# A change to a kernel

A Trainium2 kernel in Tile. Each change is traced through the code before it is run; then its result is given, and at the end why.

## The inputs

From the reference program:

~~~python
D_MODEL = 1024
BATCH = 1
SEQ = 512
DEPTH = 2
N_MIXERS = 2
N_A = (DEPTH + 1) // 2
N_B = DEPTH // 2
D_RNN = D_MODEL
LRU_BLOCKS = 16
LRU_BW = D_RNN // LRU_BLOCKS
LRU_CONV = 4
LRU_C = 8.0
RWKV_N = 64
RWKV_H = D_MODEL // RWKV_N
R_DECAY = 64
R_AAA = 64
R_GATE = 160
GN_EPS = 64e-5
D_FF = 3 * D_MODEL
FFN_CONV = 3
RMS_EPS = 1e-6
kernel_name = 'hybrid_rglru_rwkv7_convffn'
_drawn_inputs = setup_inputs
def setup_inputs(seed: int = 0) -> dict:
    key = jax.random.key(seed)
    ks = iter(jax.random.split(key, 48))
    f32 = jnp.float32
    nrm = lambda shape, scale: jax.random.normal(next(ks), shape, f32) * scale
    uni = lambda shape, lo, hi: jax.random.uniform(next(ks), shape, f32, lo, hi)
    d = D_MODEL
    u_a = uni((N_A, D_RNN), 0.9, 0.999)
    a_init = u_a ** (1.0 / LRU_C)
    return {
        'x': nrm((BATCH, SEQ, d), 1.0),
        'lru_norm': 1.0 + nrm((N_A, d), 0.02),
        'lru_w_in': nrm((N_A, d, 2 * D_RNN), d ** -0.5),
        'lru_b_in': nrm((N_A, 2 * D_RNN), 0.01),
        'lru_conv_w': nrm((N_A, LRU_CONV, D_RNN), LRU_CONV ** -0.5),
        'lru_conv_b': nrm((N_A, D_RNN), 0.01),
        'lru_gate_w': nrm((N_A, 2, LRU_BLOCKS, LRU_BW, LRU_BW), LRU_BW ** -0.5),
        'lru_gate_b': nrm((N_A, 2, LRU_BLOCKS, LRU_BW), 0.01),
        'lru_lambda': jnp.log(a_init) - jnp.log1p(-a_init),
        'lru_w_out': nrm((N_A, D_RNN, d), D_RNN ** -0.5),
        'lru_b_out': nrm((N_A, d), 0.01),
        'rwkv_norm': 1.0 + nrm((N_B, d), 0.02),
        'rwkv_mix': uni((N_B, 6, d), 0.0, 1.0),
        'rwkv_w_rkv': nrm((N_B, 3, d, d), d ** -0.5),
        'rwkv_w0': uni((N_B, d), -5.0, -1.0),
        'rwkv_w1': nrm((N_B, d, R_DECAY), d ** -0.5),
        'rwkv_w2': nrm((N_B, R_DECAY, d), 0.1 * R_DECAY ** -0.5),
        'rwkv_a0': nrm((N_B, d), 0.1),
        'rwkv_a1': nrm((N_B, d, R_AAA), d ** -0.5),
        'rwkv_a2': nrm((N_B, R_AAA, d), 0.1 * R_AAA ** -0.5),
        'rwkv_g1': nrm((N_B, d, R_GATE), d ** -0.5),
        'rwkv_g2': nrm((N_B, R_GATE, d), R_GATE ** -0.5),
        'rwkv_k_k': 0.85 + nrm((N_B, d), 0.05),
        'rwkv_k_a': 1.0 + nrm((N_B, d), 0.05),
        'rwkv_r_k': nrm((N_B, RWKV_H, RWKV_N), 0.1),
        'rwkv_ln_w': 1.0 + nrm((N_B, d), 0.02),
        'rwkv_ln_b': nrm((N_B, d), 0.01),
        'rwkv_w_out': nrm((N_B, d, d), d ** -0.5),
        'ffn_norm': 1.0 + nrm((DEPTH, d), 0.02),
        'ffn_w_up': nrm((DEPTH, d, 2 * D_FF), d ** -0.5),
        'ffn_conv_w': nrm((DEPTH, FFN_CONV, D_FF), FFN_CONV ** -0.5),
        'ffn_conv_b': nrm((DEPTH, D_FF), 0.01),
        'ffn_w_down': nrm((DEPTH, D_FF, d), D_FF ** -0.5),
        'final_norm': 1.0 + nrm((d,), 0.02),
    }
def setup_inputs(seed=0):
    import zlib
    import numpy as np
    out = dict(_drawn_inputs(seed))
    spreads = {}
    factors = {'lru_norm': 3.71,
     'lru_gate_b': 8.0,
     'lru_b_out': 16.467,
     'rwkv_norm': 3.418,
     'rwkv_w1': 8.0,
     'rwkv_w2': 8.0,
     'rwkv_a0': 2.97,
     'rwkv_a1': 3.14,
     'rwkv_a2': 3.123,
     'rwkv_k_k': 3.48,
     'rwkv_ln_w': 50.344,
     'rwkv_ln_b': 64.0,
     'ffn_conv_b': 28.751,
     'final_norm': 8.036,
     'ffn_norm': 8.0}
    for name, (base, spread) in spreads.items():
        noise = np.random.default_rng([zlib.crc32(name.encode()), seed]).standard_normal(out[name].shape)
        drawn = base * np.exp(spread * noise) if base else spread * noise
        out[name] = __import__('jax').numpy.asarray(drawn.astype(out[name].dtype))
    for name, factor in factors.items():
        out[name] = (out[name] * factor).astype(out[name].dtype)
    return out
~~~

## The kernel

This version passes the check below. Parts that the changes do not touch are left out, as marked.

~~~python
from contextlib import ExitStack
import concourse.bass as bass
import concourse.tile as tile
from concourse import mybir
from concourse.masks import make_identity
F32 = mybir.dt.float32
F32R = mybir.dt.float32r
AF = mybir.ActivationFunctionType
ALU = mybir.AluOpType
AX = mybir.AxisListType
PSUM = bass.MemoryType.PSUM
DRAM = bass.MemoryType.DRAM
NOSYNC = mybir.DependencyInfo(mybir.DependencyClass.NoSync, mybir.DependencyReason.DATA)
P = 128
D = 1024
T = 512
KB = D // P
DFF = 3072
FB = DFF // P
C = 64
NC = T // C
EPS = 1e-6
GN_EPS = 64e-5
DECAY_C = 0.6065306597126334
N4 = 24
WARM = 23
HALVES = range(2, 12)
PARAMS = [
    [("lru_b_in", 16), ("lru_conv_w", 32), ("lru_conv_b", 8),
     ("lru_gate_b", 16), ("lru_lambda", 8), ("lru_b_out", 8),
     ("rwkv_norm", 8), ("rwkv_w0", 8), ("rwkv_a0", 8), ("rwkv_k_k", 8), ("lru_norm", 8)],
    [("rwkv_mix", 48), ("rwkv_k_a", 8), ("rwkv_r_k", 8), ("rwkv_ln_w", 8),
     ("rwkv_ln_b", 8), ("ffn_norm", 16)],
# ... lines 34 to 59 left out
class Kernel:
    def __init__(self, ctx, tc, I, out):
        self.ctx, self.tc, self.nc, self.I, self.out = ctx, tc, tc.nc, I, out
    def mm3(self, ps, w, x, start, stop, more=False, pin=False):
        wh, wl = w
        xh, xl = x
        mm = lambda *a, **kw: self.nc.tensor.matmul(ps, *a, skip_group_check=more, **kw)
        first = mm(wh, xh, start=start, stop=False)
        if pin:
            self.tc.keep_in_program_order(first)
        mm(wh, xl, start=False, stop=False)
        mm(wl, xh, start=False, stop=stop)
    def push(self, task, lane=0):
        self.tasks[lane].append(task)
    def background(self, n, lane=0):
        tasks = self.tasks[lane]
        self.due[lane] += n
        while self.due[lane] >= 1:
            self.due[lane] -= 1
            while tasks and next(tasks[0], None) is None:
                tasks.pop(0)
    def need(self, what):
        while what not in self.done:
            self.background(1)
    def drain(self):
        for lane, tasks in enumerate(self.tasks):
            while tasks:
                self.background(1, lane)
        self.due = [0, 0, 0]
    def bank(self, name="ps"):
        return self.psum.tile([P, 512], F32, tag="bank", name=name, bufs=8)
    def b4(self, dt, shape, name):
        return self.xsp.tile([P] + list(shape), dt, tag="b4", name=name, bufs=N4)
    def pair(self, name):
        t = self.b4(F32R, (2, T), name)
        return t[:, 0], t[:, 1]
    def split(self, src, hi, lo, dve=False, pin=False):
        put = (self.nc.vector.tensor_copy if dve else self.nc.scalar.copy)(hi, src)
        if pin:
            self.tc.keep_in_program_order(put)
        self.pin(put)
        rest = self.nc.vector.tensor_tensor(lo, src, hi.bitcast(F32), ALU.subtract)
        self.pin(rest)
        return put, rest
    def pin(self, ins):
        return self.tc.keep_in_program_order(ins) if self.starting else ins
    def plan_weights(self):
        I = self.I
# ... lines 108 to 112 left out
        def add(w, r0, c0, k=2):
            plan.append((piece(w, r0, c0, k), k, False, None))
# ... lines 115 to 118 left out
        def ffn(l):
            up, dn = ("ffn_w_up", (l,)), ("ffn_w_down", (l,))
            def gu(n):
                self.quads[l, n] = len(plan)
                a = lambda i, j: piece(up, j * 512, (1 - i) * DFF + n * 256, 4)
                if n in HALVES:
                    for first, more in (((1, 1), (1, 0)), ((0, 0), None), ((0, 1), None), ((1, 0), (0, 0)), ((1, 1), None)):
                        plan.append((a(*first), 4, True, more and a(*more)))
                else:
                    for i, j in ((1, 0), (0, 0), (1, 1), (0, 1)):
                        plan.append((a(i, j), 4, False, None))
# ... lines 130 to 157 left out
    def weights_load(self, upto):
        while self.n_load < min(upto, len(self.plan)):
            i = self.n_load
            src, k, _, more = self.plan[i]
            if i in self.rounded:
                self.loaded[i] = self.b4(F32R, (k, D // k), f"wh{i}")
# ... lines 164 to 166 left out
            raw = self.b4(F32, (k, D // k), f"raw{i}")
            if i:
                self.nc.sync.dma_start(raw, src)
            else:
                for j in range(k):
                    self.nc.sync.dma_start(raw[:, j], src[:, j])
                    if j == 0:
                        self.nc.sync.dma_start(self.pv[:, 0:P], self.I["params"][:, 0:P])
            if more is not None:
                self.nc.gpsimd.dma_start(raw, more, accum_op=ALU.add)
            self.loaded[i] = raw
            self.n_load += 1
    def weights_split(self, upto, pin=False, between=None):
        while self.n_split < min(upto, len(self.plan)):
# ... lines 181 to 185 left out
            raw = self.loaded.pop(i)
            src, k, _, _ = self.plan[i]
            if i in self.rounded:
                lo = self.b4(F32R, (k, D // k), f"wl{i}")
                self.nc.scalar.mul(lo, raw.bitcast(F32), -1.0)
                self.nc.gpsimd.dma_start(lo, src, accum_op=ALU.add)
                self.splitted[i] = (raw, lo)
                self.n_split += 1
                continue
            hi = self.b4(F32R, (k, D // k), f"wh{i}")
            lo = self.b4(F32R, (k, D // k), f"wl{i}")
            for j in range(k) if i == 0 else [slice(0, k)]:
                put = self.split(raw[:, j], hi[:, j], lo[:, j], dve=i == 0 and j == 0, pin=pin)
# ... lines 199 to 203 left out
    def next_weights(self, ahead=2):
# ... lines 205 to 212 left out
        return self.splitted.pop(i)
    def project_gen(self, xs, evac, nob=4, kb=8, kc=2, join=2, early=None, x0=0, ahead=2):
        pss = [self.bank(f"acc{o}") for o in range(nob)]
        n = kb // kc
        for cs in [[c] for c in range(n - join)] + [list(range(max(n - join, 0), n))]:
            first = early and cs[0] == 0
            ws = [self.next_weights(1 if first else ahead) for _ in cs]
            if first:
                (wh, wl), = ws
                for part, (w, x) in enumerate(((wh, xs[0][0]), (wl, xs[0][0]), (wh, xs[0][1]))):
                    for o in range(nob):
                        ins = self.nc.tensor.matmul(pss[o], w[:, 0, o * P : (o + 1) * P], x, start=part == 0, stop=False)
                        self.tc.keep_in_program_order(ins)
                early()
                self.weights_split(2, pin=True)
            for o in range(nob):
                for c, (wh, wl) in zip(cs, ws):
                    for k in range(1 if first else 0, kc):
                        kk = c * kc + k
                        self.mm3(pss[o], (wh[:, k, o * P : (o + 1) * P], wl[:, k, o * P : (o + 1) * P]),
                                 xs[x0 + kk], kk == 0, kk == kb - 1)
# ... lines 234 to 245 left out
    def setup(self):
# ... lines 247 to 250 left out
        self.xsp = ctx.enter_context(tc.tile_pool(name="xsp", bufs=1))
        dram = ctx.enter_context(tc.tile_pool(name="dram", bufs=1, space=DRAM))
        self.xd = dram.tile([P, KB, T], F32, name="xd")
# ... lines 254 to 256 left out
        self.x = c.tile([P, KB, T], F32, tag="x", name="x", bufs=1)
# ... lines 258 to 261 left out
        nc.vector.memset(self.inv_d, 1.0 / D)
        self.mhalf = c.tile([P, 1], F32, name="mhalf")
        nc.scalar.mul(self.mhalf, self.inv_d, -0.5 * D)
# ... lines 265 to 271 left out
    def params_rest(self):
# ... lines 273 to 276 left out
        pin = self.tc.keep_in_program_order
        pin(nc.vector.tensor_scalar(self.om, self.vec("rwkv_mix", 0, 48), -1.0, 1.0, ALU.mult, ALU.add))
        pin(nc.vector.tensor_scalar(self.oka, self.vec("rwkv_k_a", 0, 8), -1.0, 1.0, ALU.mult, ALU.add))
        pin(nc.vector.tensor_scalar(self.nkk, self.vec("rwkv_k_k", 0, 8), -1.0, None, ALU.mult))
        yield 1
    def vec(self, name, i, n=1):
        c = self.col[name] + i
        return self.pv[:, c : c + n]
    def norm_begin(self):
        self.sqacc = self.xsp.tile([P, T], F32, tag="sq", name="sqacc", bufs=3)
    def scaled_block(self, cb, gain, room=None):
        nc = self.nc
        xb = self.x[:, cb, :]
        hi, lo = room or self.pair(f"xs{cb}")
        self.pin(nc.scalar.mul(hi, xb, gain))
        self.pin(nc.vector.scalar_tensor_tensor(lo, xb, gain, hi.bitcast(F32), ALU.mult, ALU.subtract))
        return hi, lo
    def norm_block(self, cb, gain, room=None):
        x = self.scaled_block(cb, gain, room)
        self.squares(cb)
        return x
    def squares(self, cb):
        nc, xb = self.nc, self.x[:, cb, :]
        if cb == 0:
            self.pin(nc.scalar.activation(self.sqacc, xb, AF.Square))
        else:
            sq = self.xsp.tile([P, T], F32, tag="sq", name="sq", bufs=3)
            self.pin(nc.scalar.activation(sq, xb, AF.Square))
            self.pin(nc.vector.tensor_tensor(self.sqacc, self.sqacc, sq, ALU.add))
    def norm_end(self, rbs):
        nc = self.nc
        ps = self.bank("ssq")
        for b in range(4):
            nc.tensor.matmul(ps[:, b : b + 1], self.sqacc[:, b * P : (b + 1) * P], self.inv_d, start=True, stop=True)
        ms = self.xsp.tile([P, 4], F32, tag="ms", name="ms", bufs=2)
        self.pin(nc.vector.tensor_scalar(ms, ps[:, :4], EPS, None, ALU.add))
        yield from self.inverse_root(ms, rbs)
    def inverse_root(self, ms, rbs):
        nc = self.nc
        rs = self.rs = self.xsp.tile([P, 4], F32, tag="rs", name="rs", bufs=2)
# ... lines 317 to 321 left out
        rb = self.xsp.tile([P, T], F32, tag="sq", name="rb", bufs=3)
        nc.scalar.copy(rb, pb)
        rbs.append(rb)
        yield 1
    def load_x(self):
        nc = self.nc
        xT = self.I["xT"]
        for cb in range(2):
            nc.scalar.dma_start(self.x[:, cb], xT[:, cb])
# ... lines 331 to 335 left out
        ps = self.bank("warm")
# ... lines 337 to 339 left out
        xs = []
        def block(cb):
            xs.append(self.scaled_block(cb, self.vec("lru_norm", cb)))
        return xs, block
    def lru(self):
        nc, tc, I = self.nc, self.tc, self.I
        xs, block = self.load_x()
        with tc.tile_pool(name="lru", bufs=1) as pool:
# ... lines 348 to 350 left out
            def blocks():
                for cb in range(2, KB):
                    block(cb)
                    yield 1
                for cb in range(KB):
                    self.squares(cb)
# ... lines 357 to 362 left out
            half = lambda e: slice(e * 64, e * 64 + 64)
# ... lines 364 to 368 left out
            def gate_weights():
                lam, bu = self.vec("lru_lambda", 0, 8), self.vec("lru_b_in", 8, 8)
                self.pin(nc.vector.tensor_scalar(nb, bu, -1.0, None, ALU.mult))
                y, s, s2 = (pool.tile([P, 8], F32, name=n) for n in ("spy", "sps", "sps2"))
                self.pin(nc.scalar.activation(y, lam, AF.Abs))
                nc.scalar.activation(y, y, AF.Exp, scale=-1.0)
                self.pin(nc.vector.tensor_scalar(s, y, 2.0, None, ALU.add))
# ... lines 376 to 390 left out
                self.pin(nc.vector.tensor_tensor(cb2, self.vec("lru_conv_w", 0, 8), self.vec("lru_conv_w", 8, 8), ALU.add))
# ... lines 392 to 396 left out
                for e in range(2):
                    self.pin(nc.scalar.copy(gbi[half(1 - e)], self.vec("lru_gate_b", 8, 8)[half(e)]))
                yield from self.params_rest()
                graw = self.b4(F32, (8, P), "graw")
                nc.sync.dma_start(graw, I["gates"])
                yield 1
                yield 1
                self.split(graw, gh, gl)
# ... lines 405 to 409 left out
            def taken(o, ps):
                held.append((o, ps))
                if o == 0:
                    self.need("squares")
                    self.weights_split(6)
                    next(root)
                    self.push(gate_weights())
                elif o == 2:
                    next(root)
                while rbs and held:
                    take(*held.pop(0))
# ... lines 421 to 425 left out
            def smooth(b):
                u = us.pop(b)
# ... lines 428 to 437 left out
            def gates(b):
# ... lines 439 to 441 left out
                xr, xh, xl = ready.pop(b)
                ps = [self.bank("pg") for _ in range(2)]
# ... lines 444 to 490 left out
            for g in range(2):
                self.project(xs, (lambda o, ps: take(4 + o, ps)) if g else taken, rate=1.2, join=2 if g else 1, early=None if g else lambda: block(1))
# ... lines 493 to 499 left out
            self.project(xs, branch, rate=1.9)
            self.push(gated(range(4), "th"))
            self.push(recur(range(4, 8), "gelu"))
            self.project(xs, lambda o, ps: branch(4 + o, ps), rate=1.9)
# ... lines 504 to 513 left out
    def ffn(self, l, xs, finish, after=None):
        nc, tc = self.nc, self.tc
        last = l == 1
        with tc.tile_pool(name=f"ffn{l}", bufs=1) as pool:
# ... lines 518 to 525 left out
            if last:
                xtok = pool.tile([P, 4, D], F32, name="xtok")
            def by_tokens():
                for b in range(4):
                    for h in range(2):
# ... lines 531 to 533 left out
                        nc.scalar.copy(xtok[:, b, h * 512 : (h + 1) * 512], ps)
                        yield 1
            def start(c):
                if c == 0:
                    norm.append(self.norm_end(rbs))
                    next(norm[0])
                elif c == 1:
                    next(norm[0])
# ... lines 542 to 545 left out
            sums = [pool.tile([P, 2, 4, H], F32R, tag="xt", name="xt", bufs=4) for _ in range(4)]
            gain = lambda b: self.vec("ffn_norm", l * 8 + b)
            def operands():
                n1, t2, t3, t4 = sums
                def parts(t, k, f):
                    nc.scalar.copy(t[:, 0, k], f)
# ... lines 552 to 565 left out
                    stt(d[:, 1], x2[:, H:], gain(4 + k), d[:, 0], ALU.mult, ALU.subtract)
                    parts(t3, k, d[:, 1])
                op = {i: [tuple(part[:, h] for part in xs[k + k0][:2]) for k in range(4)]
                      for i, k0, h in ((1, 0, slice(0, H)), (2, 4, slice(0, H)), (3, 4, slice(H, T)))}
                for i, v in ((5, n1), (6, t2), (7, t3), (4, t4)):
                    op[i] = [(v[:, 0, k], v[:, 1, k]) for k in range(4)]
                return op
            op = {}
            def moved():
                free = []
                for k in range(8):
                    for p, h in ((1, slice(0, H)),) if k < 4 else ((2, slice(0, H)), (3, slice(H, T))):
                        both = []
                        for part in xs[k][:2]:
                            if not free:
                                room = self.b4(F32R, (D,), "xm")
                                free.extend(room[:, 48 + i * H : 48 + (i + 1) * H] for i in range(3))
                            both.append(free.pop(0))
                            nc.scalar.copy(both[-1], part[:, h].bitcast(F32))
                        op[p][k % 4] = tuple(both)
                    if k % 2:
                        yield 1
            moving = moved()
            def behind(ins, prev):
                tc.add_manual_dep(ins.ins, prev.ins.name, NOSYNC, reason="order")
            def later(ins, n, p):
                if n in pairs and p in pairs[n].at:
                    behind(ins, pairs[n].at[p][1])
            def hidden(n):
                if last and n // 2 % 2:
                    if n == 2:
# ... lines 597 to 604 left out
            class Pair:
                def __init__(pair, n):
                    pair.n, pair.gp = n, gpads[n % 2]
                    pair.w, pair.bank, pair.s, pair.at, pair.bents, pair.puts = {}, {}, {}, {}, [], []
                def gate(pair, e):
# ... lines 610 to 617 left out
                    pair.bents.append(nc.scalar.activation(pair.ge[:, e], cv, AF.Gelu_apprx_tanh))
                def room(pair):
                    pair.hid = hidden(pair.n)
                    hids.extend((pair.hid[:, e, 0], pair.hid[:, e, 1]) for e in range(2))
            class Whole(Pair):
# ... lines 623 to 625 left out
                def product(pair, p):
                    hi, lo = self.next_weights()
                    k0 = int(p[1]) * 4
                    for e in range(2):
# ... lines 630 to 632 left out
                        for k in range(4):
                            c = slice(e * P, e * P + P)
                            self.mm3(ps, (hi[:, k, c], lo[:, k, c]), xs[k0 + k][:2], k0 + k == 0, k0 + k == 7)
# ... lines 636 to 638 left out
                        if p == "U1":
                            if not e:
                                pair.room()
# ... lines 642 to 645 left out
                            pair.puts.append(self.split(un, pair.hid[:, e, 0], pair.hid[:, e, 1])[0])
                        self.background(1)
            class Halves(Pair):
                order = ((1, 2, 6, 5, 7), (3, 4))
                def weights(pair, p):
                    i = quads[pair.n]
                    if p == 1:
                        self.weights_load(i + 4)
                        pair.f = dict(zip((5, 1, 2, 7), [self.loaded.pop(i + j) for j in range(4)]))
                    f = pair.f
                    if p == 6:
                        pair.sum = tt(f[1], f[5], f[1], ALU.add)
                        behind(pair.sum, pair.at[2][1])
                        f[6] = f[3] = f[1]
                    if p == 7:
                        self.weights_load(i + 5)
                        f[4] = self.loaded.pop(i + 4)
                    hi, lo = self.b4(F32R, (4, 256), f"hi{p}"), self.b4(F32R, (4, 256), f"lo{p}")
                    pair.at[p] = nc.scalar.copy(hi, f[p]), tt(lo, f[p], hi.bitcast(F32), ALU.subtract)
                    pair.w[p] = hi, lo
                    if p == 7:
                        for ins, prev in zip(pair.at[7], pair.first):
                            behind(ins, prev)
                    if p == 3:
                        for ins, prev in zip(pair.at[3], self.halved):
# ... lines 671 to 673 left out
                def product(pair, p):
                    name = {1: "A", 5: "F", 2: "D"}.get(p)
                    if name:
                        pair.bank[name] = two(self.bank("acc" + name))
                    ps = pair.bank[name or {3: "F"}.get(p, "A")]
                    hi, lo = pair.w.pop(p)
                    for e in range(2):
                        c = slice(e * P, e * P + P)
                        for k in range(4):
                            x = tuple(part[:, 0:H] for part in xs[k][:2]) if p == 1 and e == 0 and k < 2 else op[p][k]
                            self.mm3(ps[:, e], (hi[:, k, c], lo[:, k, c]), x, bool(name) and e + k == 0, e + k == 4, more=not name, pin=e + k == 0)
                        self.background(0.5)
                    s, bank, gp = pair.s, pair.bank, pair.gp
                    lo, hi = slice(0, H), slice(H, T)
                    alone = pair.n == 2
                    if p in (1, 6, 5 if alone else 7):
                        s[p] = two(t("s", 7))
                        copied = nc.scalar.copy(s[p], bank["F" if p == 5 else "A"])
                        if p == 6:
                            behind(copied, pair.at[7][0])
                        if p == 1:
                            pair.first = [copied]
                            behind(copied, pair.at[6][0])
# ... lines 697 to 702 left out
                    if p == 2:
                        pair.first.append(tt(s[1], s[1], bank["D"], ALU.add))
                        behind(pair.first[1], pair.at[6][1])
# ... lines 706 to 716 left out
                    if p == 4:
# ... lines 718 to 720 left out
                        pair.room()
                        for x, h in ((s[1], lo), (s[6], hi)):
                            tt(x, x, pair.ge[:, :, h], ALU.mult)
                            nc.scalar.copy(pair.hid[:, :, 0, h], x)
# ... lines 725 to 728 left out
            seq = [(n, p) for n in range(12) for part in kind(n).order for p in part]
            made, at, cap = [0], [0], [len(seq)]
# ... lines 731 to 737 left out
            def products(upto, more=2):
                while True:
                    n, p = seq[at[0]]
                    at[0] += 1
                    ahead(at[0] + more)
                    pairs[n].product(p)
                    if p == "G0" and n == 1:
                        self.weights_load(quads[n + 1] + 4)
                    if n == 0 and p in ("G0", "U0"):
                        start(int(p == "U0"))
                    if n == 1 and p == "G0":
                        op.update(operands())
                    if (n, p) in ((2, 6), (2, 7), (3, 3), (3, 4)):
                        next(moving)
                    if p == 5:
                        self.weights_split(quads[n] + 7)
                    if (n, p) == upto:
                        return
            held = []
            def release(ins):
                if held:
                    behind(ins, held[0])
            def down(g, b0, blocks, between=None):
                final = blocks == 8
                pieces = blocks // 2
                if last:
                    pss = [self.bank(f"acc{o}") for o in range(4)]
                    end = final and g == 1
                    for cs in [(i,) for i in range(pieces)] if between else [range(pieces)]:
                        ws = [self.next_weights() for _ in cs]
                        if final and cs[0] == 1:
                            self.weights_split(len(self.plan))
                        for b in range(4):
                            s = slice(b * P, (b + 1) * P)
                            for m in (slice(0, 256), slice(256, 512)) if end and b == 3 else (slice(0, 512),):
# ... lines 773 to 780 left out
                                if cs[-1] == pieces - 1:
                                    m = slice(g * 512 + m.start, g * 512 + m.stop)
# ... lines 783 to 787 left out
                else:
                    def ev(o, ps):
# ... lines 790 to 793 left out
                        if final:
                            if b >= 4:
                                behind(added, self.halved[1])
                            finish(b, room)
# ... lines 798 to 802 left out
            def room(b):
                if b % 2 == 0:
                    rooms.append(pool.tile([P, 2, 2, T], F32R, tag="xt", name="hx", bufs=4))
# ... lines 806 to 811 left out
            for n in range(3, 12):
# ... lines 813 to 815 left out
                ahead(at[0] + 2)
                if n < 11:
                    self.weights_load(quads[n + 1] + 2)
                def between():
# ... lines 820 to 823 left out
                    if n < 11:
                        ahead(at[0] + 3)
# ... lines 826 to 828 left out
                if n < 11:
                    down((n - 3) % 2, (n - 3) // 2 * 4, 4, between)
                    ahead(at[0] + 2)
# ... lines 832 to 836 left out
            if not last:
                after()
    def lora_weights(self):
        nc, I = self.nc, self.I
        self.lora = {}
        def scaled(t, raw, vec, i, n):
            v = vec[:, i * 8 : i * 8 + 8].unsqueeze(2).to_broadcast([P, KB, n])
            nc.vector.tensor_tensor(t, raw, v, ALU.mult)
        wa, gg2 = self.b4(F32, (KB, P), "waraw"), self.b4(F32, (KB, 32), "g2raw")
        nc.sync.dma_start(wa, I["lora"][:, :, 0:P])
        nc.sync.dma_start(gg2, I["lora"][:, :, 2 * P :])
        seconds = []
        for name in ("w2", "a2"):
            raw = self.b4(F32, (D,), "l2raw")
            for e in range(2):
                nc.sync.dma_start(raw[e * 64 : e * 64 + 64, :], I["rwkv_" + name][0])
            seconds.append(raw)
        yield 1
        mix = self.vec("rwkv_mix", 0, 48)
        for key, v in (("wa0", self.om), ("wa1", mix)):
            t = self.b4(F32, (KB, P), "lt")
            scaled(t[:, :, 0:64], wa[:, :, 0:64], v, 3, 64)
            scaled(t[:, :, 64:128], wa[:, :, 64:128], v, 4, 64)
            yield 1
            hi, lo = self.b4(F32R, (KB, P), key), self.b4(F32R, (KB, P), key)
            self.split(t, hi, lo)
            self.lora[key] = (hi, lo)
            yield 1
        g = self.b4(F32, (KB, P), "graw")
        nc.sync.dma_start(g, I["lora"][:, :, P : 2 * P])
        t = self.b4(F32, (KB, 64), "lt")
        scaled(t[:, :, 0:32], gg2, self.om, 5, 32)
        scaled(t[:, :, 32:64], gg2, mix, 5, 32)
        s = self.b4(F32R, (KB, 2, 64), "g2")
        self.split(t, s[:, :, 0], s[:, :, 1])
        self.lora["g2"] = s
        yield 1
        for key, v in (("g0", self.om), ("g1", mix)):
            t = self.b4(F32, (KB, P), "lt")
            scaled(t, g, v, 5, P)
            yield 1
            hi, lo = self.b4(F32R, (KB, P), key), self.b4(F32R, (KB, P), key)
            self.split(t, hi, lo)
            self.lora[key] = (hi, lo)
            yield 1
        self.second = []
        for raw in seconds:
            hi, lo = self.b4(F32R, (D,), "l2h"), self.b4(F32R, (D,), "l2l")
            self.split(raw, hi, lo)
            self.second.append((hi, lo))
            yield 1
    def rwkv(self):
        nc, tc = self.nc, self.tc
        x = self.x
        with tc.tile_pool(name="rbig", bufs=1) as big:
            big.tile([P, 32], F32, name="pad")
            PC = big.tile([P, KB, NC], F32, name="PC")
            selk = big.tile([P, KB, 32], F32, name="selk")
            early = [big.tile([P, 2, 2, T], F32R, tag=f"LT{i}", name=f"early{i}", bufs=1) for i in range(2)]
            again = lambda name, *shape, dt=F32: big.tile([P] + list(shape), dt, tag=name, name=name, bufs=1)
            self.LT, self.big = lambda i: again(f"LT{i}", 32, C), big
            with tc.tile_pool(name="rl", bufs=1) as pool:
                AR, BK = ([again(f"{part}{i}", 4, 4, 4 * C) for i in range(2)] for part in ("AR", "BK"))
                mk, mr = self.rwkv_lora_k(pool, AR, BK, early)
            LTs = {}
            with tc.tile_pool(name="rk", bufs=1) as pool:
                mv = self.rwkv_krv(pool, mk, mr, AR, BK, PC, selk, LTs)
            with tc.tile_pool(name="rch", bufs=1) as pool:
                return self.rwkv_chunks(pool, mv, AR, BK, PC, selk, LTs, again)
    def mix(self, i, cb, at=None, late=False, dve=(False, False)):
        nc, h = self.nc, self.x
        mt = self.xsp.tile([P, T], F32, tag="sq", name="mt", bufs=3)
        v = self.om[:, i * 8 + cb : i * 8 + cb + 1]
        if dve[0]:
            nc.vector.tensor_scalar(mt, h[:, cb, :], v, None, ALU.mult)
        else:
            m = nc.scalar.mul(mt, h[:, cb, :], v)
            if late:
                self.tc.keep_in_program_order(m)
        nc.vector.scalar_tensor_tensor(mt[:, 1:], h[:, cb, : T - 1], self.vec("rwkv_mix", i * 8 + cb), mt[:, 1:], ALU.mult, ALU.add)
        hi, lo = at or self.pair("mix")
        self.split(mt, hi, lo, dve[1])
        return hi, lo
    def mixes(self, i, out):
        for cb in range(len(out), KB):
            out.append(self.mix(i, cb, late=True, dve=(False, True) if i == 0 else (True, False)))
            yield 1
    @staticmethod
    def inner(t, b):
# ... lines 926 to 932 left out
    def rwkv_lora(self, xs):
# ... lines 934 to 936 left out
        w = lambda key, cb: (L[key][0][:, cb, :], L[key][1][:, cb, :])
        ps = {}
        self.mk, rbs = [], []
        norm = self.norm_end(rbs)
        def first(*keys):
            for key in keys:
                ps[key] = self.bank("l" + key)
            for cb in range(KB):
                for key in keys:
                    self.mm3(ps[key], w(key, cb), xs[cb], cb == 0, cb == KB - 1)
                if cb in (2, 4) and not rbs:
                    next(norm)
        def first_g2():
            ps["g2"] = self.bank("lg2")
            for cb in range(KB):
                xh, xl = xs[cb]
                nc.tensor.matmul(ps["g2"], L["g2"][:, cb].rearrange("p e n -> p (e n)"), xh, start=cb == 0, stop=cb == KB - 1)
            for cb in range(KB):
                nc.tensor.matmul(ps["g2"][0:64], L["g2"][:, cb, 0], xs[cb][1], start=False, stop=cb == KB - 1, skip_group_check=True)
        def mixes(n):
            for cb in range(len(self.mk), n):
                nc.vector.scalar_tensor_tensor(self.x[:, cb, :], self.x[:, cb, :], self.vec("rwkv_norm", cb), rbs[0], ALU.mult, ALU.mult)
                self.mk.append(self.mix(1, cb))
# ... lines 960 to 966 left out
    def rwkv_lora_k(self, pool, AR, BK, early):
        nc, I = self.nc, self.I
        (ps, rb), mk = self.first, self.mk
        def shifted(cur, old, name):
            f = pool.tile([P, T], F32, tag="lf", name=name, bufs=2)
            g = pool.tile([P, T + 1], F32, tag="lo", name=name, bufs=1)
# ... lines 973 to 980 left out
        nc.scalar.copy(ta[64:128, :], f[64:128, :])
        nc.vector.tensor_tensor(ta[0:64, :], f[64:128, :], ta[64:128, :].bitcast(F32), ALU.subtract)
        nc.scalar.copy(tw[0:64, :], f[0:64, :])
        nc.vector.tensor_tensor(tw[64:128, :], f[0:64, :], tw[0:64, :].bitcast(F32), ALU.subtract)
        nc.vector.scalar_tensor_tensor(self.x[:, 7, :], self.x[:, 7, :], self.vec("rwkv_norm", 7), rb, ALU.mult, ALU.mult)
        mk.append(self.mix(1, 7))
        def gate():
# ... lines 988 to 992 left out
            f3 = pool.tile([P, T + 1], F32, tag="lo", name="lf3", bufs=1)[0:32]
            nc.scalar.copy(f2, ps["g2"][64:128, :])
# ... lines 995 to 997 left out
            nc.scalar.copy(f3[:, 1:], f2[32:64, :])
# ... lines 999 to 1002 left out
        def second():
# ... lines 1004 to 1008 left out
            for _ in range(5):
                yield 1
            for b in range(KB):
                s = slice(b * P, (b + 1) * P)
# ... lines 1013 to 1027 left out
        def rest():
            for cb in range(4):
                v = early[cb // 2]
                mr.append(self.mix(0, cb, (v[:, cb % 2, 0], v[:, cb % 2, 1]), dve=(False, True)))
                yield 1
        self.push(rest())
        self.project(mk, lambda o, ps: nc.scalar.copy(self.outer(BK, o), self.bytok(ps)), rate=1.9, ahead=3)
        self.drain()
        return mk, mr
    def rwkv_krv(self, pool, mk, mr, AR, BK, PC, selk, LTs):
# ... lines 1038 to 1044 left out
        for e in range(2):
            hb = slice(e * 64, e * 64 + 64)
            for b in range(4):
                for part in (0, 32):
                    c = part + 2 * b + e
                    nc.gpsimd.memset(sel[hb, b, c : c + 1], 1.0)
            for b in range(KB):
                nc.gpsimd.tensor_copy(selk[hb, b, e : e + 1], self.vec("rwkv_r_k", b)[hb])
        backs = []
        def selection():
# ... lines 1055 to 1057 left out
            backs.append(self.b4(F32R, (4 * P,), "back")[0:40])
            nc.scalar.copy(backs[0], psb[0:40, :])
# ... lines 1060 to 1068 left out
        def prepare(g):
# ... lines 1070 to 1073 left out
            for j in range(4):
# ... lines 1075 to 1078 left out
                if j % 2 == 0:
                    two = self.b4(F32, (2, T), "sq")
# ... lines 1081 to 1088 left out
                sqs.append(sq)
# ... lines 1090 to 1096 left out
                else:
                    nc.scalar.copy(rr, pp[:, :, :, 1:])
# ... lines 1099 to 1101 left out
                nc.scalar.copy(PC[:, b, :], pad[:, :, C])
                yield 1
            ss = t("tmp", 1)
            copied = nc.scalar.copy(ss, ssq)
            yield 1
            pt = self.bank("sst")
            for c in range(4):
                nc.tensor.transpose(pt[:, c * P : (c + 1) * P], ss[:, c * P : (c + 1) * P], self.ident)
            pv = pt.rearrange("p (c j w) -> p c j w", c=4, w=32)[:, :, :, 0:2]
            nc.vector.tensor_scalar(n8[:, :, 0:8].rearrange("p c (j e) -> p c j e", e=2), pv, 1e-24, None, ALU.max)
            for part in (32, 0):
                last = nc.vector.reciprocal(n8[:, :, part : part + 8], n8[:, :, 0:8])
            tail.update(act=copied, dve=last)
            for _ in range(3 if g else 1):
                yield 1
            pr = self.bank("rec")
            for c in range(4):
                nc.tensor.transpose(pr[0:40, c * P : (c + 1) * P], n8[:, c, :], self.ident)
            rec = self.b4(F32R, (T,), "rec")[0:40]
            (nc.vector.tensor_copy if g else nc.scalar.copy)(rec, pr[0:40])
            nc.vector.tensor_tensor(rec[32:40], pr[32:40], rec[32:40].bitcast(F32), ALU.subtract)
            yield 1
            for j in range(4):
                b = g * 4 + j
                Lc = self.inner(AR, b)
                pb = self.bank("knb")
                nc.tensor.matmul(pb, backs[0][:, j * P : (j + 1) * P], rec, start=True, stop=True)
                nc.vector.scalar_tensor_tensor(Lc, Lc, self.nkk[:, b : b + 1], bytok(pb), ALU.mult, ALU.mult)
                if j == 3:
                    self.done.add(("prepare", g))
# ... lines 1132 to 1137 left out
        def trail(i, out, counts):
            gen = self.mixes(i, out)
            return lambda c: [next(gen, None) for _ in range(counts[c])]
        self.push(prepare(0))
        mv = []
        self.project(mk, lambda o, ps: nc.scalar.copy(self.outer(BK, 4 + o), bytok(ps)), after=trail(0, mr, (0, 0, 2, 2)), rate=1.2, ahead=3)
# ... lines 1144 to 1147 left out
        self.tasks[0].extend(self.tasks[1])
        self.tasks[1].clear()
        return mv
    def project_tokens(self, xs, evac):
        nc = self.nc
        pss = [self.bank(f"acc{o}").rearrange("p (e n) -> p e n", e=2) for o in range(2)]
        for c in range(2):
            wh, wl = self.next_weights(3)
            for b in range(4):
                s = slice(b * P, (b + 1) * P)
                ps = pss[b // 2][:, b % 2, :]
                for k in range(4):
                    kk = c * 4 + k
                    hh, hl = xs[kk]
# ... lines 1162 to 1168 left out
    def solve(self, H, AR, BK, LTs):
        nc = self.nc
        half = lambda i: slice(i * 64, i * 64 + 64)
        while ("prepare", H) not in self.done:
            yield 1
        O = self.b4(F32, (32, 32), "O")
# ... lines 1175 to 1177 left out
        else:
            D0 = self.b4(F32, (32, 32), "D0")
        by = lambda t, c, h: t.rearrange("p (c i h) t -> p c i h t", c=4, h=2)[:, c : c + 2, :, h, :]
        for c in range(0, 4, 2):
            pvs = [self.bank("aab").rearrange("p (c i t) -> p c i t", c=2, t=C) for _ in range(2)]
            for i in range(8):
                for q in range(2):
                    w = slice((1 + q) * C, (2 + q) * C)
# ... lines 1186 to 1190 left out
            for h in range(2):
                pv = pvs[h]
                nc.scalar.copy(by(D0, c, h), pv[:, :, :, 0:32])
                for e in range(2):
                    lo, hi = slice(e * 64, e * 64 + 32), slice(e * 64 + 32, e * 64 + 64)
                    nc.scalar.copy(by(D0, c, h)[hi], pv[hi, :, :, 32:64])
                    nc.scalar.copy(by(O, c, h)[lo], pv[lo, :, :, 32:64])
                yield 1
        if not H:
            A = self.b4(F32, (32, 32), "A")
        nc.vector.transpose(A, D0.rearrange("p u t -> p t u"))
        tmp = D0.rearrange("p u t -> p (u t)")
        X = self.b4(F32, (32, 32), "X")
# ... lines 1204 to 1216 left out
        xn = self.b4(F32, (32, 32), "XN")
        nc.vector.transpose(xn.rearrange("p u s -> p s u"), X.rearrange("p t s -> p s t"))
        yield 1
        for q in range(2):
            hi = slice(q * 64 + 32, q * 64 + 64)
# ... lines 1222 to 1227 left out
        m1 = self.b4(F32, (32, 32), "M1")
        lo = [slice(q * 64, q * 64 + 32) for q in range(2)]
        hi = [slice(q * 64 + 32, q * 64 + 64) for q in range(2)]
        bank = lambda name: self.bank(name).rearrange("p (u s) -> p u s", s=32)
        for g in range(2):
            us = slice(g * 16, g * 16 + 16)
            pvs = [bank("m1p") for _ in range(2)]
# ... lines 1235 to 1238 left out
            for q in range(2):
                nc.scalar.copy(m1[hi[q], us, :], pvs[q][hi[q]])
            yield 1
        for g in range(2):
            us = slice(g * 16, g * 16 + 16)
            pvs = [bank("ltp") for _ in range(2)]
# ... lines 1245 to 1248 left out
            for q in range(2):
                nc.scalar.copy(LT[lo[q], us, 32:64], pvs[q][lo[q]])
            yield 1
    def rwkv_chunks(self, pool, mv, AR, BK, PC, selk, LTs, again):
        nc, tc, I = self.nc, self.tc, self.I
        V = self.x.rearrange("p k t -> p (k t)").rearrange("p (c n) -> p c n", c=4)
        half = lambda i: slice(i * 64, i * 64 + 64)
        rts = pool.tile([P, 4, C], F32, name="rts")
        e1 = pool.tile([P, 2, 2, C], F32, name="e1")
        decay = pool.tile([P, KB, 2, NC], F32, name="decay")
        for h in range(2):
            for e in range(2):
                nc.scalar.copy(decay[half(e), :, h, :], PC[half(h)])
# ... lines 1262 to 1274 left out
        def tokens(g):
            n = g * 256
            return self.project_tokens(mv, lambda e, ps: nc.scalar.copy(V[:, 2 * e : 2 * e + 2, n : n + 256], ps))
# ... lines 1278 to 1335 left out
        def step(n, between):
            gs = groups(n)
            W, tok, uv = sets.pop(n)
            more = n < 2 * NC
# ... lines 1340 to 1492 left out
        def first_half():
# ... lines 1494 to 1500 left out
            xs = [ys[b] for b in range(4)]
# ... lines 1502 to 1559 left out
        xs = {}
# ... lines 1561 to 1567 left out
    def run(self):
# ... lines 1569 to 1571 left out
        xs = self.lru()
# ... lines 1573 to 1577 left out
        xs = self.rwkv()
        fgs = []
        def finish(b, n, xt, pool):
            if not fgs:
                fgs.append(pool.tile([P, 2, D], F32, tag="xt", name="fg", bufs=4)[:, 0])
                nc.gpsimd.dma_start(fgs[0], self.I["final_norm"].unsqueeze(0).to_broadcast([P, D]))
                fgs.append(pool.tile([P, 4, 6], F32, name="fss"))
            fg, ss = fgs[0], fgs[1][:, b]
            part = {0: 0, 512: 1, 768: 2}[n.start]
# ... lines 1587 to 1652 left out
~~~

## The check

Each version is built for the chip and then run in the instruction-level simulator with its race detector on. The run must end, and the outputs must be finite and agree with the reference within bounds. A version can fail by a data race, a semaphore race, a deadlock, NaN or inf, wrong values, a read of memory that it has not written, or a refusal by the build. The simulator fills memory that was never written with NaN and refuses most reads of bytes that still belong to an earlier tile. Tile gives a tile its slot at its first write; tiles of one tag take their slots in the order in which the code first writes them, while other ready work may be reordered; a deadlock over slots is found when the kernel is built.

## Change 1, to the kernel above

~~~diff
--- before.py
+++ after.py
@@ -22,7 +22,7 @@
 EPS = 1e-6
 GN_EPS = 64e-5
 DECAY_C = 0.6065306597126334
-N4 = 24
+N4, NF = 16, 8
 WARM = 23
 HALVES = range(2, 12)
 PARAMS = [
@@ -88,10 +88,10 @@
         self.due = [0, 0, 0]
     def bank(self, name="ps"):
         return self.psum.tile([P, 512], F32, tag="bank", name=name, bufs=8)
-    def b4(self, dt, shape, name):
-        return self.xsp.tile([P] + list(shape), dt, tag="b4", name=name, bufs=N4)
-    def pair(self, name):
-        t = self.b4(F32R, (2, T), name)
+    def b4(self, dt, shape, name, far=False):
+        return self.xsp.tile([P] + list(shape), dt, tag="c4" if far else "b4", name=name, bufs=NF if far else N4)
+    def pair(self, name, far=False):
+        t = self.b4(F32R, (2, T), name, far)
         return t[:, 0], t[:, 1]
     def split(self, src, hi, lo, dve=False, pin=False):
         put = (self.nc.vector.tensor_copy if dve else self.nc.scalar.copy)(hi, src)
@@ -287,7 +287,7 @@
     def scaled_block(self, cb, gain, room=None):
         nc = self.nc
         xb = self.x[:, cb, :]
-        hi, lo = room or self.pair(f"xs{cb}")
+        hi, lo = room or self.pair(f"xs{cb}", True)
         self.pin(nc.scalar.mul(hi, xb, gain))
         self.pin(nc.vector.scalar_tensor_tensor(lo, xb, gain, hi.bitcast(F32), ALU.mult, ALU.subtract))
         return hi, lo
@@ -571,21 +571,6 @@
                     op[i] = [(v[:, 0, k], v[:, 1, k]) for k in range(4)]
                 return op
             op = {}
-            def moved():
-                free = []
-                for k in range(8):
-                    for p, h in ((1, slice(0, H)),) if k < 4 else ((2, slice(0, H)), (3, slice(H, T))):
-                        both = []
-                        for part in xs[k][:2]:
-                            if not free:
-                                room = self.b4(F32R, (D,), "xm")
-                                free.extend(room[:, 48 + i * H : 48 + (i + 1) * H] for i in range(3))
-                            both.append(free.pop(0))
-                            nc.scalar.copy(both[-1], part[:, h].bitcast(F32))
-                        op[p][k % 4] = tuple(both)
-                    if k % 2:
-                        yield 1
-            moving = moved()
             def behind(ins, prev):
                 tc.add_manual_dep(ins.ins, prev.ins.name, NOSYNC, reason="order")
             def later(ins, n, p):
@@ -680,8 +665,7 @@
                     for e in range(2):
                         c = slice(e * P, e * P + P)
                         for k in range(4):
-                            x = tuple(part[:, 0:H] for part in xs[k][:2]) if p == 1 and e == 0 and k < 2 else op[p][k]
-                            self.mm3(ps[:, e], (hi[:, k, c], lo[:, k, c]), x, bool(name) and e + k == 0, e + k == 4, more=not name, pin=e + k == 0)
+                            self.mm3(ps[:, e], (hi[:, k, c], lo[:, k, c]), op[p][k], bool(name) and e + k == 0, e + k == 4, more=not name, pin=e + k == 0)
                         self.background(0.5)
                     s, bank, gp = pair.s, pair.bank, pair.gp
                     lo, hi = slice(0, H), slice(H, T)
@@ -747,8 +731,6 @@
                         start(int(p == "U0"))
                     if n == 1 and p == "G0":
                         op.update(operands())
-                    if (n, p) in ((2, 6), (2, 7), (3, 3), (3, 4)):
-                        next(moving)
                     if p == 5:
                         self.weights_split(quads[n] + 7)
                     if (n, p) == upto:
@@ -842,19 +824,19 @@
         def scaled(t, raw, vec, i, n):
             v = vec[:, i * 8 : i * 8 + 8].unsqueeze(2).to_broadcast([P, KB, n])
             nc.vector.tensor_tensor(t, raw, v, ALU.mult)
-        wa, gg2 = self.b4(F32, (KB, P), "waraw"), self.b4(F32, (KB, 32), "g2raw")
+        wa, gg2 = self.b4(F32, (KB, P), "waraw", True), self.b4(F32, (KB, 32), "g2raw", True)
         nc.sync.dma_start(wa, I["lora"][:, :, 0:P])
         nc.sync.dma_start(gg2, I["lora"][:, :, 2 * P :])
         seconds = []
         for name in ("w2", "a2"):
-            raw = self.b4(F32, (D,), "l2raw")
+            raw = self.b4(F32, (D,), "l2raw", True)
             for e in range(2):
                 nc.sync.dma_start(raw[e * 64 : e * 64 + 64, :], I["rwkv_" + name][0])
             seconds.append(raw)
         yield 1
         mix = self.vec("rwkv_mix", 0, 48)
         for key, v in (("wa0", self.om), ("wa1", mix)):
-            t = self.b4(F32, (KB, P), "lt")
+            t = self.b4(F32, (KB, P), "lt", True)
             scaled(t[:, :, 0:64], wa[:, :, 0:64], v, 3, 64)
             scaled(t[:, :, 64:128], wa[:, :, 64:128], v, 4, 64)
             yield 1
@@ -862,9 +844,9 @@
             self.split(t, hi, lo)
             self.lora[key] = (hi, lo)
             yield 1
-        g = self.b4(F32, (KB, P), "graw")
+        g = self.b4(F32, (KB, P), "graw", True)
         nc.sync.dma_start(g, I["lora"][:, :, P : 2 * P])
-        t = self.b4(F32, (KB, 64), "lt")
+        t = self.b4(F32, (KB, 64), "lt", True)
         scaled(t[:, :, 0:32], gg2, self.om, 5, 32)
         scaled(t[:, :, 32:64], gg2, mix, 5, 32)
         s = self.b4(F32R, (KB, 2, 64), "g2")
@@ -872,7 +854,7 @@
         self.lora["g2"] = s
         yield 1
         for key, v in (("g0", self.om), ("g1", mix)):
-            t = self.b4(F32, (KB, P), "lt")
+            t = self.b4(F32, (KB, P), "lt", True)
             scaled(t, g, v, 5, P)
             yield 1
             hi, lo = self.b4(F32R, (KB, P), key), self.b4(F32R, (KB, P), key)
@@ -914,7 +896,7 @@
             if late:
                 self.tc.keep_in_program_order(m)
         nc.vector.scalar_tensor_tensor(mt[:, 1:], h[:, cb, : T - 1], self.vec("rwkv_mix", i * 8 + cb), mt[:, 1:], ALU.mult, ALU.add)
-        hi, lo = at or self.pair("mix")
+        hi, lo = at or self.pair("mix", i > 0)
         self.split(mt, hi, lo, dve[1])
         return hi, lo
     def mixes(self, i, out):
~~~

### Trace

1. Diff in order.
 - `N4 = 24` becomes `N4, NF = 16, 8`: the tag "b4" shrinks to 16 slots and a new tag "c4" has 8.
 - `b4` and `pair` gain `far`, which selects "c4".
 - `scaled_block` without a `room` takes its pair from "c4".
 - `moved()` and `moving` go, with their "xm" tiles and the rewriting of `op[1]`, `op[2]`, `op[3]`.
 - `Halves.product` always reads `op[p][k]`.
 - The four `next(moving)` calls go.
 - In `lora_weights`, "waraw", "g2raw", two "l2raw", "graw" and five "lt" tiles move to "c4". Its hi and lo results stay in "b4".
 - `mix` without `at` puts i > 0 in "c4" and i == 0 in "b4".

2. Space and shapes. Both tags hold at most 4096 bytes per partition: (2, T) fp32 is 2·512·4, (KB, P) is 1024·4 and (D,) is 1024·4. 16 + 8 equals 24, so the total does not change, and no tile grew. Every operand stays in SBUF with its old dtype, so no engine rule is newly met.

3. Values in the FFN. Does `op` still hold every operand? `operands()` builds `op[i] = [tuple(part[:, h] for part in xs[k + k0][:2]) for k in range(4)]` for (1, 0, first half), (2, 4, first half) and (3, 4, second half). `moved()` wrote the same halves: k < 4 to p 1, and k ≥ 4 to p 2 and 3, at index k % 4. The removed special case for p == 1, e == 0, k < 2 read `xs[k]` over 0:H, which is `op[1][k]`. Entries 4 to 7 come from `sums` and do not change. `op.update(operands())` runs at n == 1, "G0", and the first Halves pair is n == 2. So the products get the same numbers from bytes already written.

4. Order removed with `moved()`. Its instructions were ScalarE copies; none of the printed `behind` calls names one of them. Tile's own dependencies cover the reads of `xs`, so no race follows. What changes is lifetime: all eight `xs` tiles now live from the end of the previous phase until the products of n == 11 read `op[1..3]`. Previously the `xs` tiles were replaced by 24 pieces at three per tile, again eight tiles, beside `xs[0]` and `xs[1]`, which the special case still read. The count is therefore no higher, with 8 in "c4" and 16 left for the rest.

5. LRU phase. `scaled_block` is used for cb 0 to 7, hence 8 "c4" tiles, exactly NF. They are read through the four input projections. The next users of `scaled_block` run after that code, so their first writes wait for releases that depend on nothing later. Weights use "b4" only, with 16 slots, as many as were left beside `xs` before. This closes on the two counts.

6. RWKV mixes. `mk` (i = 1) has 8 tiles, filling "c4". `mr` takes `early` for cb 0 to 3 through `at`, and later ones come from `pair("mix", False)` in "b4": 4 tiles. The index used for `mv`, and the call that fills it, are left out. If i is 2, `mv` needs 8 "c4" slots after `mk` is last read by `self.project(mk, ... after=trail(0, mr, (0, 0, 2, 2)))`. That is a handover from one set to the next and not a cycle.

7. `lora_weights`: temporaries. Ten "c4" tiles in code order: waraw, g2raw, l2raw, l2raw, lt, lt, graw, lt, lt, lt. The first two lt tiles are released by their own splits and waraw after wa1, so the set by itself fits 8. The two l2raw stay until the end. By itself this closes.

8. `lora_weights`: results. "b4" results live until the LoRA products: wa0 2, wa1 2, g2 1, g0 2, g1 2, and `second` 2 × 2 = 4. The sum is 13. With N4 = 16 only 3 slots are left for anything else of "b4". Before the change, 24 − 13 = 11 remained until `mk` tiles were written.

9. What needs "b4" meanwhile? `weights_split` needs raw, hi and lo for one piece: 3. But `project_gen` ends with `list(range(max(n - join, 0), n))`, and the default `join=2` gathers `ws` of two pieces before the first `mm3`. That is two hi and two lo, 4 tiles, with raws in front of them. 13 + 4 = 17 exceeds 16. If all 13 results are emitted before the last joined chunk of the down projection, the lo of the second piece waits for a slot. No LoRA tile is released before `rwkv_lora` reads it, and that reads operands which `finish` makes from the projection. This is a cycle. The join of the call inside `down` is left out, so the count holds for the default only.

10. Does the old code have the same cycle? With 24 slots and the FFN operands dead by the final `down`, 13 + 4 plus raws fits within 24. The old tag lent the operand slots to the weights at exactly this time. The new split reserves them for "c4", which by then holds only temporaries.

11. A second cycle around "c4". The tag is full with the FFN's `xs` until the products of n == 11 (step 4). If a step of `lora_weights` runs from `background(0.5)` inside a Halves product, "waraw" waits for `xs`. Then "lt" waits, and then the "b4" tile "wa0", whose first write is `self.split(t, hi, lo)`, waits too. Tiles of one tag are first written in code order, so a later `hi{p}` of n == 11 stands behind "wa0". That product is what would release `xs`. Tile may reorder other ready work, but not that order. The line that pushes `lora_weights` is left out. The products and `down` are the work beside which `background` runs, and `after()` is called within the FFN pool, so an early push is likely but not proven.

12. Other places. `solve` takes O, D0, A, X, XN and M1, six tiles of "b4" beside weights, four `mr` pairs at most and the "back", "sq" and "rec" tiles, likely within 16. Allocations inside `step` and `first_half` are left out. PSUM banks and semaphores are not touched.

13. Weighing. Values, shapes, space and dependencies hold. The fault that can be met is over slots: steps 9 and 11 each form a cycle in the handover from the first FFN to RWKV, and such a cycle would appear when the kernel is built. Both rest partly on where `lora_weights` is pushed, which is unseen. If it passes, the riskiest access is the first write of "waraw" in a slot of `xs`, ordered by the release of `xs`. The forecast is a deadlock, with real doubt.

Verdict before the run: it deadlocks (chance of passing: 42 in 100).

### Result

The version deadlocked.

~~~text
DeadlockException: Deadlock detected!
Tile wh105_4945 (needed by I-4947, InstTensorCopy from kernel.py::97) is waiting for a slot of tag 'b4' of pool 'xsp' (bufs=16); all of that tag's slots are held by g0_4863, g0_4864, g1_4900, g1_4901, g2_4846, l2h_4918, l2h_4935, l2l_4919, l2l_4936, raw105_4819, wa0_4806, wa0_4807, wa1_4831, wa1_4832, wh106_4867, wh107_4943.
If the tiles on a line above must be live at the same time, raise bufs= for their tag or give some of them another tag.
  line 1631, in kernel: with tile.TileContext(nc) as tc:
~~~

## Trying a fix

Step 9 found this fault: `wh105` waits on 'b4' (bufs=16) behind the 13 LoRA results it counted, with `raw105`, `wh106` and `wh107` beside them. With `wh105` and `wl105` the need is 18. A repair must free two slots; moving results that die in `rwkv_lora` spares `second`, which lives longer.

~~~diff
--- before.py
+++ after.py
@@ -841,5 +841,6 @@
             scaled(t[:, :, 64:128], wa[:, :, 64:128], v, 4, 64)
             yield 1
-            hi, lo = self.b4(F32R, (KB, P), key), self.b4(F32R, (KB, P), key)
+            far = key == "wa0"
+            hi, lo = self.b4(F32R, (KB, P), key, far), self.b4(F32R, (KB, P), key, far)
             self.split(t, hi, lo)
             self.lora[key] = (hi, lo)
@@ -858,5 +859,6 @@
             scaled(t, g, v, 5, P)
             yield 1
-            hi, lo = self.b4(F32R, (KB, P), key), self.b4(F32R, (KB, P), key)
+            far = key == "g1"
+            hi, lo = self.b4(F32R, (KB, P), key, far), self.b4(F32R, (KB, P), key, far)
             self.split(t, hi, lo)
             self.lora[key] = (hi, lo)
~~~

Nine results stay in "b4", so 9 + 5 = 14 of 16. In "c4" the two raws, `wa0`, the g1 pair and the passing temporaries reach at most 8 at a time. Later `mk` tiles wait in "c4" for the reads of `wa0` and `g1`, which do not depend on `mk`. The space total stays 24 tiles. The risk is a later handover in left-out lines, hidden by this deadlock. Chance of passing: 66 in 100.

The patched version passed the check.

The pass confirms that two pairs moved to "c4" clear the wait, and that no later handover deadlocks; the patched version was not run on a chip. It cures the fault and keeps both tags; it gives up only "c4" as a tag for temporaries and operands. No run tested either pair alone. That `wa0` and `g1` "die in `rwkv_lora`" while `second` "lives longer" rests partly on left-out lines: the calls of `first` and the body of `second()`.

## Why change 1 failed

A slot is freed only when its tile's last use is done, so a tag must hold every tile that stays live until a later phase and is first written ahead of work that must still run before that phase and, beside them, as many tiles as that work keeps live at one time. The rule comes from how Tile gives slots within a tag. Before the change one tag of 24 lent the dead FFN operands' room to the LoRA results and the weights together. The path from these weights through `finish` to the LoRA products is likely, as the joining lines are left out.

On a chip. The build stops while the instructions are being ordered, so no program exists and nothing reaches a chip.

The trace in hindsight. Steps 8 and 9 decided it: the thirteen results and the three slots left beside them hold. Step 9 names the wrong weight tiles: it counts the two hi and two lo of a joined pair and says "the lo of the second piece waits for a slot". The message shows no such pair: a hi waits, behind one raw and the wh tiles of two later pieces. Step 9 took the default `join=2`; the call in `down` is left out. Step 10's "fits within 24" is borne out by the kernel above, which passes. Step 11's cycle through "c4" did not form in the failing build: all thirteen results hold slots, and they are split from "c4" temporaries, so those had been given theirs. It did not form in the patched version either. That step rested on the unseen push of `lora_weights`.

To carry over. When a change splits one pool tag into two, count for each tag the tiles that stay live until a later phase, and add the most tiles of other work that are live beside them at one time: here the raw, hi and lo tiles of a weight piece that must be used before that phase can start, and the tiles of pieces already loaded ahead.
